# A change to a kernel

A Trainium2 kernel in Tile for eight cores. Each change is traced through the code before it is run; then its result is given, and at the end why.

## The inputs

From the reference program:

~~~python
D_MODEL = 1024
BATCH = 1
SEQ = 512
DEPTH = 1
HEAD_DIM = 64
POOL_WINDOWS = (2, 4, 8, 16)
POOL_WIDTH = D_MODEL // 4
POOL_GROUP = POOL_WIDTH // len(POOL_WINDOWS)
RWKV_WIDTH = 3 * D_MODEL // 8
RWKV_HEADS = RWKV_WIDTH // HEAD_DIM
DECAY_LORA = 64
ICLR_LORA = 64
GATE_LORA = 128
VRES_LORA = 32
RWKV_GN_EPS = 64e-5
RWKV_COLS = 3 * RWKV_WIDTH + DECAY_LORA + ICLR_LORA + GATE_LORA
MLSTM_WIDTH = D_MODEL - POOL_WIDTH - RWKV_WIDTH
MLSTM_HEADS = MLSTM_WIDTH // HEAD_DIM
MLSTM_CONV = 4
MLSTM_CHUNK = 64
MLSTM_COLS = 4 * MLSTM_WIDTH + 2 * MLSTM_HEADS
D_MIX = POOL_WIDTH + RWKV_WIDTH + MLSTM_WIDTH
D_IN = POOL_WIDTH + RWKV_COLS + MLSTM_COLS
N_EXPERTS = 32
TOP_K = 4
D_FF = D_MODEL
SWIGLU_LIMIT = 7.0
SWIGLU_ALPHA = 1.702
MOE_BLOCK = 256
LN_EPS = 1e-5
DEEPNORM_ALPHA = (2 * DEPTH) ** 0.25
DEEPNORM_BETA = (8 * DEPTH) ** -0.25
kernel_name = 'hybrid_pool_rwkv7_mlstm_moe_deepnorm'
F32 = jnp.float32
~~~

The reference program's inputs, by name, type and shape, before any split over the cores:

~~~text
x: bfloat16 [1, 512, 1024]
w_in: bfloat16 [1, 1024, 3212]
pool_w: bfloat16 [1, 4, 64, 64]
pool_scale: bfloat16 [1, 256]
rwkv_mu: bfloat16 [1, 1408]
rwkv_w0: bfloat16 [1, 384]
rwkv_w2: bfloat16 [1, 64, 384]
rwkv_a0: bfloat16 [1, 384]
rwkv_a2: bfloat16 [1, 64, 384]
rwkv_g2: bfloat16 [1, 128, 384]
rwkv_kk_scale: bfloat16 [1, 384]
rwkv_ka: bfloat16 [1, 384]
rwkv_rk: bfloat16 [1, 6, 64]
rwkv_lnx_g: bfloat16 [1, 384]
rwkv_lnx_b: bfloat16 [1, 384]
rwkv_v0: bfloat16 [0, 384]
rwkv_v1: bfloat16 [0, 1024, 32]
rwkv_v2: bfloat16 [0, 32, 384]
mlstm_conv_w: bfloat16 [1, 4, 768]
mlstm_conv_b: bfloat16 [1, 768]
mlstm_b_i: bfloat16 [1, 6]
mlstm_b_f: bfloat16 [1, 6]
mlstm_norm_g: bfloat16 [1, 384]
w_out: bfloat16 [1, 1024, 1024]
ln1_g: bfloat16 [1, 1024]
ln1_b: bfloat16 [1, 1024]
router_w: bfloat16 [1, 1024, 32]
router_b: bfloat16 [1, 32]
w_gate_up: bfloat16 [1, 32, 1024, 2048]
b_gate_up: bfloat16 [1, 32, 2048]
w_down: bfloat16 [1, 32, 1024, 1024]
b_down: bfloat16 [1, 32, 1024]
ln2_g: bfloat16 [1, 1024]
ln2_b: bfloat16 [1, 1024]
~~~

## The kernel

This version passes the check below. Parts that the changes do not touch are left out, as marked.

~~~python
import ml_dtypes
import numpy as np
import concourse.bass as bass
import concourse.tile as tile
from concourse import mybir
A = mybir.AluOpType
AF = mybir.ActivationFunctionType
F32 = mybir.dt.float32
BF = mybir.dt.bfloat16
ALPHA = 2.0 ** 0.25
CAP = 128
GROUPS = [list(range(8))]
def input_shard_spec():
    ax = ("core_a", "core_b", "hbm")
    return {
        "w_gate_up": (None, ax, None, None),
        "w_down": (None, ax, None, None),
        "b_gate_up": (None, ax, None),
    }
def _consts():
    p = np.arange(128)
    q, r = p // 64, p % 64
# ... lines 23 to 34 left out
    cols["iota"] = np.tile(np.arange(CAP)[None, :], (128, 1))
    cols["caus"] = le
    cols["rst"] = np.tile((np.arange(256) % 64 != 0)[None, :], (128, 1))
# ... lines 38 to 43 left out
    def pack(d, dt):
        off, o = {}, 0
        for k, v in d.items():
            off[k] = (o, v.shape[1])
            o += v.shape[1]
        return off, np.concatenate([np.asarray(v, np.float32) for v in d.values()], 1).astype(dt)
# ... lines 50 to 59 left out
def kernel(tc, ins, outs, dbg=None):
    nc = tc.nc
    mm = nc.tensor.matmul
    act = nc.scalar.activation
    dve, pool_e, sc = nc.vector, nc.gpsimd, nc.scalar
# ... lines 65 to 69 left out
    rc_d = nc.inline_tensor(rc, name="c_rc")
    def dump(name, ap):
        if dbg is not None and dbg.get("name") == name:
            nc.gpsimd.dma_start(out=dbg["out"](ap), in_=ap)
    ctxs = []
    def openp(name, space="sb", bufs=1, **kw):
        g = (tc.sbuf_pool if space == "sb" else tc.psum_pool)(name=name, bufs=bufs, **kw)
        ctxs.append(g)
        return g, g.__enter__()
# ... lines 79 to 82 left out
    def ps(name, dt=F32):
        return psp.tile([128, 512 if dt == F32 else 1024], dt, name=name, tag="ps")
    def bcast(ap, shape):
        return ap.to_broadcast(shape)
    cb = per.tile([128, ba.shape[1]], BF, name="cb")
    cf = per.tile([128, fa.shape[1]], F32, name="cf")
    def C(k):
        o, n = bo[k]
        return cb[:, o:o + n]
    def CF(k):
        o, n = fo[k]
        return cf[:, o:o + n]
    yall = per.tile([128, 8, 64], BF, name="yall")
    allh = per.tile([128, 4, 2, 512], BF, name="allh")
    gm = per.tile([128, 4, 4], F32, name="gm")
    hf = per.tile([128, 512], F32, name="hf")
    hb = per.tile([128, 512], BF, name="hb")
    lnp = per.tile([128, 4, 512], BF, name="lnp")
    rb = per.tile([128, 32], BF, name="rb")
    bgu_r = per.tile([64, 128], BF, name="bgu_r")
    bgu = per.tile([128, 64], F32, name="bgu")
    bgu1 = per.tile([128, 64], F32, name="bgu1")
    bdn = per.tile([32, 1024], BF, name="bdn")
    gT = per.tile([32, 64], BF, name="gT")
    prjA = wp.tile([128, 8192], BF, name="wgu", tag="wgu", bufs=6)
    prjB = wp.tile([128, 8192], BF, name="wgu", tag="wgu", bufs=6)
# ... lines 109 to 113 left out
    wo = wp.tile([128, 8, 1024], BF, name="wdn", tag="wdn", bufs=1)
    mixg, mx = openp("mix")
    tpg, tp = openp("tmp", bufs=2)
    pw = mx.tile([64, 138], BF, name="pw")
    cw = mx.tile([128, 5], BF, name="cw")
    mugd = mx.tile([128, 1], BF, name="mugd")
    bif = mx.tile([128, 2], BF, name="bif")
    rows = mx.tile([128, 3, 64], BF, name="rows")
    w2bd = mx.tile([128, 2, 128], BF, name="w2bd")
    g2 = mx.tile([128, 64], BF, name="g2")
    pwt = mx.tile([128, 2, 64], BF, name="pwt")
    psc = mx.tile([128, 2], BF, name="psc")
    rct = mx.tile([128, 2, 64], F32, name="rct")
    xr = mx.tile([128, 512], BF, name="xr")
    rwb = mx.tile([128, 8, 32], BF, name="rwb")
    lnr = mx.tile([16, 128], BF, name="lnr")
    w_in = ins["w_in"]
    ld = nc.sync.dma_start
    la = nc.scalar.dma_start
    lg_ = nc.gpsimd.dma_start
# ... lines 134 to 140 left out
    def wsl(o, n, dyn):
        src = w_in[0, :, bass.ds(h * dyn + o, n)] if dyn else w_in[0, :, o:o + n]
        return src.rearrange("(k p) n -> p k n", p=128)
    ld(out=Wh[:, :, 192:448], in_=wsl(R0 + 1152, 256, 0))
    for c0, o in ((64, R0 + 384), (0, R0), (128, R0 + 768)):
        ld(out=Wh[:, :, c0:c0 + 64], in_=wsl(o, 64, 64))
    with nc.allow_non_contiguous_dma(reason="gate columns"):
        ld(out=Wg, in_=wsl(Q0 + 1536, 12, 0))
    for i in (2, 3, 0, 1):
        ld(out=Wh[:, :, 448 + 64 * i:512 + 64 * i], in_=wsl(Q0 + 384 * i, 64, 64))
    ld(out=Wp[:], in_=wsl(0, 256, 0))
    def hsl(name):
        return ins[name][0, bass.ds(h * 64, 64)].unsqueeze(1)
    with nc.allow_non_contiguous_dma(reason="small params"):
        la(out=pw[:, 3:5], in_=ins["rwkv_mu"][0, 1152:1280].rearrange("(g c) -> c g", g=2))
        la(out=pw[:, 10:74], in_=ins["rwkv_w2"][0, :, bass.ds(h * 64, 64)])
        la(out=pw[:, 74:138], in_=ins["rwkv_a2"][0, :, bass.ds(h * 64, 64)])
        la(out=cb[:, 128:], in_=cb_d[:, 128:])
        mu3 = ins["rwkv_mu"][0, 0:1152].rearrange("(g c) -> g c", g=3)[:, bass.ds(h * 64, 64)]
        lg_(out=pw[:, 0:3], in_=mu3.rearrange("g c -> c g"))
        lg_(out=pw[:, 5:6], in_=hsl("rwkv_w0"))
        lg_(out=pw[:, 6:7], in_=hsl("rwkv_a0"))
        lg_(out=pw[:, 7:8], in_=hsl("rwkv_kk_scale"))
        lg_(out=pw[:, 8:9], in_=hsl("rwkv_ka"))
        lg_(out=pw[:, 9:10], in_=ins["rwkv_rk"][0, bass.ds(h, 1), :].rearrange("a c -> c a"))
        lg_(out=mugd[:], in_=ins["rwkv_mu"][0, 1280:1408].unsqueeze(1))
        for j, n in enumerate(("mlstm_b_i", "mlstm_b_f")):
            lg_(out=bif[:, j:j + 1], in_=ins[n][0, bass.ds(h, 1)].partition_broadcast(128))
        for j in range(2):
            lg_(out=cw[64 * j:64 * j + 64, 0:4], in_=ins["mlstm_conv_w"][0, :, bass.ds(h * 64 + 384 * j, 64)].rearrange("t c -> c t"))
            lg_(out=cw[64 * j:64 * j + 64, 4:5], in_=ins["mlstm_conv_b"][0, bass.ds(h * 64 + 384 * j, 64)].unsqueeze(1))
    def late_loads():
        ld(out=cf[:], in_=cf_d[:, :])
        for g in range(2):
            ld(out=pwt[64 * g:64 * g + 64, :, :], in_=ins["pool_w"][0, g:4:2, :, :].rearrange("j c d -> c j d"))
        ld(out=rct[:], in_=rc_d[bass.ds(pid, 1), :, :].rearrange("a p (j t) -> p (a j) t", j=2))
        with nc.allow_non_contiguous_dma(reason="small params"):
            ld(out=psc[:], in_=ins["pool_scale"][0, :].rearrange("(j c) -> c j", j=2))
        ld(out=g2[:], in_=ins["rwkv_g2"][0, :, bass.ds(h * 64, 64)])
        for j, n in enumerate(("rwkv_lnx_g", "rwkv_lnx_b", "mlstm_norm_g")):
            ld(out=rows[:, j, :], in_=ins[n][0, bass.ds(h * 64, 64)].partition_broadcast(128))
    smalls = []
    def later_loads():
        def ld(**kw):
            smalls.append(kw)
        ld(out=rwb[:], in_=ins["router_w"][0, :, :].rearrange("(k p) e -> p k e", p=128))
        for j, n in enumerate(("ln1_g", "ln1_b")):
            ld(out=lnr[8 * j:8 * j + 8, :], in_=ins[n][0, :].rearrange("(k p) -> k p", p=128))
        ld(out=rb[:], in_=ins["router_b"][0, :].partition_broadcast(128))
        for dh in range(2):
            ld(out=xr[64 * dh:64 * dh + 64, :], in_=ins["x"][0, bass.ds(pid * 64, 64), 512 * dh:512 * dh + 512])
        for j, n in enumerate(("ln1_g", "ln1_b", "ln2_g", "ln2_b")):
            for dh in range(2):
                ld(out=lnp[64 * dh:64 * dh + 64, j, :], in_=ins[n][0, 512 * dh:512 * dh + 512].partition_broadcast(64))
        ld(out=bgu_r[:], in_=ins["b_gate_up"][0, :, :].rearrange("e (b f) -> (e b) f", f=128))
        ld(out=bdn[:], in_=ins["b_down"][0, :, :])
    wgu, wdn, wld = [None] * 4, [None] * 4, []
    depth = [6]
    def wdma(out, in_):
        i = nc.sync.dma_start(out=out, in_=in_)
        if len(wld) >= 6:
            tc.add_manual_dep(i.ins, wld[-depth[0]].ins.name, mybir.DependencyInfo(mybir.DependencyClass.Sync, mybir.DependencyReason.DATA), reason="throttle")
        wld.append(i)
        if smalls:
            nc.sync.dma_start(**smalls.pop(0))
    def load_gu(e):
        wgu[e] = []
        src = ins["w_gate_up"][0, e, :, :].rearrange("(k p) (t q n) -> p k t q n", p=128, t=2, q=2)
        for q in range(2):
            t = wp.tile([128, 8192], BF, name="wgu", tag="wgu", bufs=6)
            w = t[:].rearrange("p (k t n) -> p k t n", k=8, t=2)
            wgu[e].append(w)
            for k in range(0, 8, 2):
                for t_ in range(2):
                    wdma(w[:, k:k + 2, t_, :], src[:, k:k + 2, t_, q, :])
    def load_dn(e):
        t = wp.tile([128, 8, 1024], BF, name="wdn", tag="wdn", bufs=1) if e % 2 == 0 else wp2.tile([128, 8, 1024], BF, name="wdn", tag="wdn2")
        wdn[e] = t[:]
        src = ins["w_down"][0, e, :, :].rearrange("(k p) n -> p k n", p=128)
        for k in range(0, 8, 2):
            wdma(wdn[e][:, k:k + 2, :], src[:, k:k + 2, :])
# ... lines 222 to 230 left out
    man = tc.manual_schedule(engines={mybir.EngineType.Activation})
    f2 = lambda a: a.rearrange("p a b -> p (a b)")
    ident = C("ident")
    ALL = slice(0, 128)
    Hs = [slice(0, 64), slice(64, 128)]
    def t32(name, tag=None, dt=F32):
        return mx.tile([128, 4, 64], dt, name=name, tag=tag or name)
    def bdt(name, shape):
        t = mx.tile(shape, BF, name=name)
        dve.memset(t[:], 0.0)
        return t
    dve.memset(xT[:, :, 0:16], 0.0)
    w2bd_z = dve.memset(w2bd[:], 0.0)
    Vbd, Bbd, Kbd, RKbd = (bdt(n, [128, 4, 128]) for n in ("Vbd", "Bbd", "Kbd", "RKbd"))
    ARbd = bdt("ARbd", [128, 4, 2, 128])
    eps = mx.tile([128, 4], F32, name="eps")
    for j, v in enumerate((64e-5, 1e-5, 1.0, float(15 * np.log(2.0)))):
        dve.memset(eps[:, j:j + 1], v)
    epl = per.tile([128, 1], F32, name="epl")
    cnt_ = per.tile([1, 4], mybir.dt.int32, name="cnt")
    ovf_ = per.tile([1, 1], mybir.dt.int32, name="ovf")
    dve.memset(epl[:], 1e-5)
    Va = mx.tile([128, 4, 65], BF, name="Va")
    dve.memset(Va[:, :, 64:65], 1.0)
    man.__enter__()
    nc.scalar.preload_act_table_set("exp_and_others")
    n_ev = 0
    for b in range(4):
        for kh in range(2):
            pt = ps("xt", BF)
            for k4 in range(4):
                k = kh * 4 + k4
                nc.tensor.transpose(pt[:, k4 * 128:(k4 + 1) * 128], x_sb[:, b, k * 128:(k + 1) * 128], ident)
            dst = xT[:, kh * 4:kh * 4 + 4, 16 + 128 * b:144 + 128 * b]
            src = pt[:, 0:512].rearrange("p (k t) -> p k t", k=4)
            if n_ev % 2:
                sc.copy(dst, src)
            else:
                dve.tensor_copy(dst, src)
            n_ev += 1
    pp = ps("par")
    mm(pp[:, 0:138], lhsT=C("dup")[0:64, :], rhs=pw[:], start=True, stop=True)
    par = mx.tile([128, 10], F32, name="par")
    dve.tensor_copy(par[:], pp[:, 0:10])
    for g in range(2):
        sc.copy(w2bd[Hs[g], :, Hs[g]], pp[Hs[g], 10:138].rearrange("p (j n) -> p j n", j=2))
    par2 = mx.tile([128, 10], F32, name="par2")
    dve.tensor_scalar(par2[:], par[:], -1.0, 1.0, op0=A.mult, op1=A.add)
    hpar = mx.tile([128, 10], F32, name="hpar")
    dve.tensor_scalar(hpar[:], par[:], 0.5, None, op0=A.mult)
    kab = mx.tile([128, 1], F32, name="kab")
    dve.tensor_scalar(kab[:], par[:, 8:9], -0.5, 1.0, op0=A.mult, op1=A.add)
    def win(k, s, n, w, stride=128):
        a = xT[:, k, s:s + w]
        return bass.AP(a.tensor, a.offset, [list(a.ap[0]), [stride, n], [1, w]])
    def proj_par(c0, name):
        pt = ps(name)
        v = pt[:, 0:260].rearrange("p (n w) -> p n w", n=4)
        for k in range(8):
            for q in range(2):
                mm(v[64 * q:64 * q + 64], lhsT=Wh[:, k, c0:c0 + 64], rhs=win(k, 15 + 64 * q, 4, 65), start=k == 0, stop=k == 7)
        return v
    def mix(v, i, out_list):
        t = tp.tile([128, 4, 64], F32, name="mixt", tag="mixt")
        act(t[:], v[:, :, 0:64], AF.Copy, scale=par[:, i:i + 1])
        for (o, s) in out_list:
            dve.scalar_tensor_tensor(o, v[s, :, 1:65], par2[s, i:i + 1], t[s], op0=A.mult, op1=A.add)
    wdp = proj_par(192, "wd")
    adp = proj_par(256, "ad")
    wdm = t32("wdm", dt=BF)
    mix(wdp, 3, [(wdm[:], ALL)])
    adm = t32("adm", dt=BF)
    mix(adp, 4, [(adm[:], ALL)])
    thb = t32("thb", dt=BF)
    act(thb[:], wdm[:], AF.Tanh)
    kp = proj_par(64, "k")
    zp = ps("zp")
    mm(zp[:, 256:512], lhsT=w2bd[:, 1, :], rhs=f2(adm[:]), start=True, stop=True, skip_group_check=True)
    mm(zp[:, 0:256], lhsT=w2bd[:, 0, :], rhs=f2(thb[:]), start=True, stop=True, skip_group_check=True)
    tw, ta = t32("tw"), t32("ta")
    act(f2(tw[:]), zp[:, 0:256], AF.Tanh, scale=0.5, bias=hpar[:, 5:6])
    act(f2(ta[:]), zp[:, 256:512], AF.Tanh, scale=0.5, bias=hpar[:, 6:7])
    km = t32("km")
    mix(kp, 1, [(km[:], ALL)])
    lw = t32("lw")
    cdec = -0.5 * float(np.exp(-0.5))
    dve.tensor_scalar(lw[:], tw[:], cdec, cdec, op0=A.mult, op1=A.add)
    G = t32("G")
    dve.tensor_tensor_scan(f2(G[:]), C("rst"), f2(lw[:]), 0.0, op0=A.mult, op1=A.add)
    Gm1 = t32("Gm1", "tw")
    pool_e.tensor_tensor(Gm1[:], G[:], lw[:], op=A.subtract)
    sqk = t32("sqk", dt=BF)
    act(sqk[:], km[:], AF.Square, scale=par[:, 7:8])
    rp = proj_par(0, "r")
    vp = proj_par(128, "v")
    sp_ = ps("ssum")
    mm(sp_[:, 0:256], lhsT=C("obd"), rhs=f2(sqk[:]), start=True, stop=True)
    kq = t32("kq")
    pool_e.tensor_scalar(kq[:], ta[:], hpar[:, 8:9], kab[:], op0=A.mult, op1=A.add)
    ssm = t32("ssm", "lw")
    rm = t32("rm")
    eP, eN, ePm = t32("eP"), t32("eN"), t32("ePm")
    mix(rp, 0, [(rm[:], ALL)])
    mix(vp, 2, [(Vbd[s, :, s], s) for s in Hs])
    dve.tensor_scalar(f2(ssm[:]), sp_[:, 0:256], 1e-24, None, op0=A.max)
    cwf = mx.tile([128, 5], F32, name="cwf")
    pool_e.tensor_copy(cwf[:], cw[:])
    gdp = mx.tile([128, 2], F32, name="gdp")
    pool_e.tensor_copy(gdp[:, 0:1], mugd[:])
    pool_e.tensor_scalar(gdp[:, 1:2], mugd[:], -1.0, 1.0, op0=A.mult, op1=A.add)
    sgd = mx.tile([128, 512], BF, name="sgd")
    def gate_proj(hf_):
        gp = ps("gd")
        for k in range(8):
            mm(gp[:, 0:257], lhsT=Wh[:, k, 320:448], rhs=xT[:, k, 15 + 256 * hf_:272 + 256 * hf_], start=k == 0, stop=k == 7)
        return gp
    def gate_gen(hf_):
        gp = gps[hf_]
        gt = tp.tile([128, 256], F32, name="gt", tag="mixt")
        act(gt[:], gp[:, 0:256], AF.Copy, scale=gdp[:, 0:1])
        dve.scalar_tensor_tensor(gt[:], gp[:, 1:257], gdp[:, 1:2], gt[:], op0=A.mult, op1=A.add)
        yield
        act(gt[:], gt[:], AF.Tanh, scale=0.5)
        pool_e.tensor_scalar(sgd[:, 256 * hf_:256 * hf_ + 256], gt[:], 0.5, 0.5, op0=A.mult, op1=A.add)
        yield
    QTm = mx.tile([64, 512], BF, name="QTm")
    KTm = mx.tile([64, 512], BF, name="KTm")
    def conv_proj(hf_):
        qp = ps("qk")
        for k in range(8):
            mm(qp[:, 0:259], lhsT=Wh[:, k, 448:576], rhs=xT[:, k, 13 + 256 * hf_:272 + 256 * hf_], start=k == 0, stop=k == 7)
        return qp
    def conv_gen(hf_):
        qp = qps[hf_]
        u = tp.tile([128, 256], F32, name="cu", tag="cu")
        act(u[:], qp[:, 0:256], AF.Identity, scale=cwf[:, 0:1], bias=cwf[:, 4:5])
        for i in range(1, 4):
            dve.scalar_tensor_tensor(u[:], qp[:, i:i + 256], cwf[:, i:i + 1], u[:], op0=A.mult, op1=A.add)
            if i == 2:
                yield
        yield
        eu = tp.tile([128, 256], F32, name="eu", tag="cu")
        act(eu[:], u[:], AF.Tanh, scale=0.5)
        for d, s in ((QTm, Hs[0]), (KTm, Hs[1])):
            dve.scalar_tensor_tensor(d[:, 256 * hf_:256 * hf_ + 256], eu[s], 1.0, u[s], op0=A.add, op1=A.mult)
        yield
    for g in range(2):
        pool_e.tensor_copy(Wh[:, :, 704 + g:705 + g], Wg[:, :, bass.ds(h + 6 * g, 1)])
    so = t32("so")
    gif = mx.tile([128, 2, 4], F32, name="gif")
    biff = mx.tile([128, 2], F32, name="biff")
# ... lines 382 to 399 left out
    kkn = t32("kkn")
    dve.scalar_tensor_tensor(kkn[:], km[:], par[:, 7:8], ssm[:], op0=A.mult, op1=A.mult)
    bb = t32("bb")
    dve.scalar_tensor_tensor(bb[:], ta[:], 1.0, kkn[:], op0=A.add, op1=A.mult)
    for s in Hs:
        dve.scalar_tensor_tensor(ARbd[s, :, 0, s], kkn[s], -1.0, ePm[s], op0=A.mult, op1=A.mult)
        dve.scalar_tensor_tensor(Bbd[s, :, s], bb[s], 0.5, eN[s], op0=A.mult, op1=A.mult)
    pool_e.tensor_tensor(kq[:], km[:], kq[:], op=A.mult)
    for s in Hs:
        dve.tensor_tensor(ARbd[s, :, 1, s], rm[s], eP[s], op=A.mult)
        pool_e.tensor_tensor(Kbd[s, :, s], kq[s], eN[s], op=A.mult)
    ab = mx.tile([128, 4], F32, name="ab")
# ... lines 412 to 418 left out
    for j in range(2):
        act(so[:, 2 * j:2 * j + 2, :], v3s[j][:, :, 64:128], AF.Tanh, scale=0.5)
        sc.copy(Va[:, 2 * j:2 * j + 2, 0:64], v3s[j][:, :, 0:64])
    rmk = t32("rmk", "tw")
    pool_e.tensor_scalar(rmk[:], rm[:], par[:, 9:10], None, op0=A.mult)
    for s in Hs:
        pool_e.tensor_tensor(RKbd[s, :, s], rmk[s], kq[s], op=A.mult)
    for b_ in range(4):
# ... lines 427 to 429 left out
    Yc = mx.tile([128, 4, 128], BF, name="Yc")
    nst = mx.tile([128, 2, 4, 6], F32, name="nst")
    nmv = mx.tile([128, 2, 4, 2], F32, name="nmv")
    nrs = mx.tile([128, 2, 4], F32, name="nrs")
    def stats(y, p, j):
        dve.bn_stats(nst[:, j, p, :], y)
        dve.bn_aggr(nmv[:, j, p, :], nst[:, j, p, :])
    def rstd(j, p0, p1):
        act(nrs[:, j, p0:p1], nmv[:, j, p0:p1, 1], AF.Ln, bias=eps[:, j:j + 1])
        act(nrs[:, j, p0:p1], nrs[:, j, p0:p1], AF.Exp, scale=-0.5)
    def pool_gen():
        xo = mx.tile([128, 8, 80], BF, name="xo")
        pool_e.tensor_copy(xo[:], xT[:, :, bass.ds(pid * 64, 80)])
        yield
        pu = ps("pu")
        for j in range(2):
            for k in range(8):
                mm(pu[:, 80 * j:80 * j + 80], lhsT=Wp[:, k, 128 * j:128 * j + 128], rhs=xo[:, k, :], start=k == 0, stop=k == 7, skip_group_check=True)
        u0 = mx.tile([128, 2, 80], F32, name="u0")
        sc.copy(u0[:].rearrange("p a b -> p (a b)"), pu[:, 0:160])
        s2 = mx.tile([128, 2, 80], F32, name="s2")
        s4 = mx.tile([128, 2, 80], F32, name="s4")
        s8 = mx.tile([128, 80], F32, name="s8")
        s16 = mx.tile([128, 80], F32, name="s16")
        pool_e.tensor_tensor(s2[:, :, 1:80], u0[:, :, 1:80], u0[:, :, 0:79], op=A.add)
        pool_e.tensor_tensor(s4[:, :, 3:80], s2[:, :, 3:80], s2[:, :, 1:78], op=A.add)
        yield
        pool_e.tensor_tensor(s8[:, 7:80], s4[:, 1, 7:80], s4[:, 1, 3:76], op=A.add)
        pool_e.tensor_tensor(s16[:, 15:80], s8[:, 15:80], s8[:, 7:72], op=A.add)
        dp = mx.tile([128, 2, 64], F32, name="dp")
        for j, g, srcw in ((0, 0, s2[0:64, 0, 16:80]), (0, 1, s4[64:128, 0, 16:80]), (1, 0, s8[0:64, 16:80]), (1, 1, s16[64:128, 16:80])):
            pool_e.tensor_tensor(dp[Hs[g], j, :], srcw, rct[Hs[g], j, :], op=A.mult)
        yield
        dpb = mx.tile([128, 2, 64], BF, name="dpb")
        pool_e.tensor_tensor(dpb[:], dp[:], u0[:, :, 16:80], op=A.subtract)
        pscf = mx.tile([128, 2], F32, name="pscf")
        pool_e.tensor_copy(pscf[:], psc[:])
        dpb_t[:] = [dpb, pscf]
        yield
    dpb_t = []
    def pool_fin():
        dpb, pscf = dpb_t
        py = ps("py")
        for j in range(2):
            for g in range(2):
                mm(py[Hs[g], 64 * j:64 * j + 64], lhsT=pwt[Hs[g], j, :], rhs=dpb[Hs[g], j, :], start=True, stop=True, skip_group_check=True)
        for j in range(2):
            act(yP[:, j, :], py[:, 64 * j:64 * j + 64], AF.Copy, scale=pscf[:, j:j + 1])
    yP = mx.tile([128, 2, 64], BF, name="yP")
    def ml_gen():
        lf = mx.tile([128, 4], F32, name="lf")
        dve.scalar_tensor_tensor(lf[:], gif[:, 1, :], 0.0, ab[:], op0=A.min, op1=A.subtract)
        pF = ps("pF")
        mm(pF[:, 0:4], lhsT=CF("triinc"), rhs=lf[:], start=True, stop=False, skip_group_check=True)
        for j in range(3):
            mm(pF[:, j + 1:4], lhsT=CF("onesf"), rhs=lf[:, j:j + 1].to_broadcast([128, 3 - j]), start=False, stop=j == 2, skip_group_check=True)
        yield
        Ft = mx.tile([128, 4], F32, name="Ft")
        dve.tensor_copy(Ft[:], pF[:, 0:4])
        beta = mx.tile([128, 4], F32, name="beta")
        dve.tensor_tensor(beta[:], gif[:, 0, :], Ft[:], op=A.subtract)
        dg = mx.tile([128, 4, 128], F32, name="dg", tag="t2k")
        for j in range(4):
            act(dg[:, j, :], CF("identf"), AF.Copy, scale=beta[:, j:j + 1])
        yield
        pB = ps("pB")
        for j in range(4):
            mm(pB[:, 128 * j:128 * j + 128], lhsT=CF("onesf"), rhs=dg[:, j, :], start=True, stop=True, skip_group_check=True)
        yield
        mu = mx.tile([128, 512], F32, name="mu", tag="t2kz")
        for j in range(2):
            dve.tensor_tensor_scan(mu[:, 256 * j:256 * j + 256], C("ones")[:, 0:1].to_broadcast([128, 256]), pB[:, 256 * j:256 * j + 256], mu[:, 255:256] if j else 0.0, op0=A.mult, op1=A.max)
        pU = mu
        yield
        pmt = mx.tile([128, 4], F32, name="pmt")
        ed = mx.tile([128, 4, 128], F32, name="ed", tag="t2k")
        for j in range(4):
            dve.scalar_tensor_tensor(ed[:, j, :], mu[:, 128 * j:128 * j + 128], 1.0, CF("identf"), op0=A.mult, op1=A.mult, accum_out=pmt[:, j:j + 1])
        yield
        emt = mx.tile([128, 4], F32, name="emt")
        dve.tensor_tensor(emt[:], Ft[:], pmt[:, 0:4], op=A.add)
        act(emt[:], emt[:], AF.Exp, scale=-1.0)
        Em = mx.tile([128, 4, 512], BF, name="Em")
        for j in range(4):
            dve.tensor_scalar(ed[:, j, :], pU[:, 128 * j:128 * j + 128], beta[:, j:j + 1], 0.0, op0=A.subtract, op1=A.max)
        yield
        edb = mx.tile([128, 4, 128], BF, name="edb")
        act(edb[:], ed[:], AF.Exp, scale=-1.0)
        yield
        for j in range(4):
            pool_e.tensor_tensor(Em[:, j, 128 * j:128 * j + 128], edb[:, j, :], C("caus"), op=A.mult)
            if j < 3:
                act(Em[:, j, 128 * j + 128:512], pU[:, 128 * j + 128:512], AF.Exp, scale=-1.0, bias=beta[:, j:j + 1])
                yield
        pN = ps("pN")
        for j in range(4):
            pt = ps("sc")
            n = 512 - 128 * j
            mm(pt[:, 0:n], lhsT=KTm[:, 128 * j:128 * j + 128], rhs=QTm[:, 128 * j:512], start=True, stop=True)
            yield
            dve.scalar_tensor_tensor(Em[:, j, 128 * j:512], pt[:, 0:n], 1.0 / 32.0, Em[:, j, 128 * j:512], op0=A.mult, op1=A.mult)
            yield
        for t in range(4):
            for s in range(t + 1):
                mm(pN[:, 65 * t:65 * t + 65], lhsT=Em[:, s, 128 * t:128 * t + 128], rhs=Va[:, s, :], start=(s == 0), stop=s == t, skip_group_check=True)
        n3 = pN[:, 0:260].rearrange("p (a b) -> p a b", a=4)
        yield
        dn = mx.tile([128, 4], F32, name="dn")
        act(dn[:], n3[:, :, 64], AF.Abs)
# ... lines 539 to 542 left out
        hm_t[0] = hm
        yield
        for p in range(4):
            stats(hm[:, p, :], p, 1)
        yield
        for p in range(4):
            dve.scalar_tensor_tensor(hm[:, p, :], hm[:, p, :], nmv[:, 1, p, 0:1], so[:, p, :], op0=A.subtract, op1=A.mult)
        yield
    def ml_fin():
        rstd(1, 0, 4)
        for p in range(2):
            pool_e.tensor_scalar(Yc[:, p, 64:128], hm_t[0][:, p, :], nrs[:, 1, p:p + 1], None, op0=A.mult)
    hm_t = [None]
    def side_gen():
        for g in (conv_gen(0), conv_gen(1), gate_gen(0), gate_gen(1), pool_gen()):
            yield from g
    ml, pg_ = ml_gen(), side_gen()
    def bg(n=1, which=None):
        for _ in range(n):
            try:
                next(which or ml)
            except StopIteration:
                pass
    man.__exit__(None, None, None)
    msk = cb[:, bo["mus"][0]:bo["mus"][0] + 256].unsqueeze(1)
    SB = mx.tile([128, 4, 256], BF, name="SB")
    SK = mx.tile([128, 4, 256], BF, name="SK")
# ... lines 570 to 572 left out
    N_ = tp.tile([128, 4, 128], BF, name="N_", tag="N_", bufs=1)
# ... lines 574 to 580 left out
    Vt = mx.tile([128, 4, 64], BF, name="Vt")
    Bt = mx.tile([128, 4, 128], BF, name="Bt")
    Kt = mx.tile([128, 4, 128], BF, name="Kt")
    pt = ps("vt")
    for p in range(4):
        mm(pt[:, 64 * p:64 * p + 64], lhsT=Vbd[:, p, :], rhs=C("i2"), start=True, stop=True, skip_group_check=True)
    sc.copy(f2(Vt[:]), pt[:, 0:256])
    for j in range(2):
        pt = ps("scK")
# ... lines 590 to 598 left out
    R = tp.tile([128, 4, 128], BF, name="R", tag="R")
# ... lines 600 to 602 left out
    def tmaj(T, S):
        pt = ps("tt")
        for p in range(4):
            mm(pt[:, 128 * p:128 * p + 128], lhsT=S[:, p, :], rhs=ident, start=True, stop=True, skip_group_check=True)
        sc.copy(f2(T[:]), pt[:])
    for lv in range(6):
        if lv < 5:
# ... lines 610 to 617 left out
        if lv < 5:
            nn = tp.tile([128, 2, 4, 128], BF, name="nn", tag="NN")
            sc.copy(nn[:, :, 0:2, :], pq[0][:].rearrange("p (a b c) -> p a b c", a=2, b=2))
            if lv % 2:
                sc.copy(nn[:, :, 2:4, :], pq[1][:].rearrange("p (a b c) -> p a b c", a=2, b=2))
            else:
                dve.tensor_copy(nn[:, :, 2:4, :], pq[1][:].rearrange("p (a b c) -> p a b c", a=2, b=2))
            curNT, curN = nn[:, 0], nn[:, 1]
        R = tp.tile([128, 4, 128], BF, name="R", tag="R")
# ... lines 627 to 633 left out
        if lv == 3:
# ... lines 635 to 639 left out
            PL = mx.tile([64, 8], F32, name="PL")
            dve.tensor_copy(PL[:], pL[0:64, 0:8])
            bon = mx.tile([128, 4], F32, name="bon")
            dve.tensor_copy(bon[:], pL[:, 16:20])
        if lv == 0:
            plr = ps("lnT", BF)
            nc.tensor.transpose(plr[:, 0:16], lnr[:], ident[0:16, 0:16])
            lnT = mx.tile([128, 2, 8], F32, name="lnT")
            dve.tensor_copy(lnT[:].rearrange("p a b -> p (a b)"), plr[:, 0:16])
            rwg = mx.tile([128, 8, 2, 32], F32, name="rwg")
# ... lines 650 to 661 left out
    MT = mx.tile([64, 4, 128], BF, name="MT")
    QT = mx.tile([64, 4, 128], BF, name="QT")
    St = mx.tile([64, 8, 64], BF, name="St")
    def s_terms(c):
        p, q = c // 2, c % 2
        mm(pS[0:64, 64 * c:64 * c + 64], lhsT=Bt[:, p, 64 * q:64 * q + 64], rhs=R[:, p, 64:128], start=False, stop=c == 0, skip_group_check=True)
    def s_step(c):
        p, q = c // 2, c % 2
        if c > 0:
            mm(pS[0:64, 64 * c:64 * c + 64], lhsT=MT[:, p, 64 * q:64 * q + 64], rhs=St[:, c, :], start=False, stop=True, skip_group_check=True)
        dve.tensor_scalar(St[:, c + 1, :], pS[0:64, 64 * c:64 * c + 64], PL[:, 4 * q + p:4 * q + p + 1], None, op0=A.mult)
# ... lines 673 to 679 left out
    for p in range(4):
        o = slice(128 * p, 128 * p + 128)
        mm(pM[0:64, o], lhsT=C("i2"), rhs=ident, start=True, stop=False, skip_group_check=True)
        mm(pM[0:64, o], lhsT=R[:, p, 0:64], rhs=Bt[:, p, :], start=False, stop=True, skip_group_check=True)
# ... lines 684 to 711 left out
    def y_step(c):
        p, q = c // 2, c % 2
        mm(pY[64 * q:64 * q + 64, 64 * p:64 * p + 64], lhsT=QT[:, p, 64 * q:64 * q + 64], rhs=St[:, c, :], start=False, stop=True, skip_group_check=True)
    def y_pair(p):
        y = pY[:, 64 * p:64 * p + 64]
        stats(y, p, 0)
        rstd(0, p, p + 1)
        dve.scalar_tensor_tensor(yt1[:, p, :], y, nmv[:, 0, p, 0:1], G1[:, p, :], op0=A.subtract, op1=A.mult)
        dve.scalar_tensor_tensor(Yc[:, p, 0:64], yt1[:, p, :], nrs[:, 0, p:p + 1], bv[:, p, :], op0=A.mult, op1=A.add)
# ... lines 721 to 745 left out
    OE = mybir.EngineType
    lman = tc.manual_schedule(engines={OE.PE, OE.Activation, OE.DVE})
    lman.__enter__()
    def warm(n, rhs):
        t = ps("warm")
        for _ in range(n):
            mm(t[:], lhsT=ident, rhs=rhs, start=True, stop=True, skip_group_check=True)
    pm = ps("pm")
    def out_proj(ks):
        for k in ks:
            for dh in range(2):
                l = yP[:, k, :] if k < 2 else yall[:, k - 2, :]
                mm(pm[64 * dh:64 * dh + 64, :], lhsT=l, rhs=wo[:, k, 512 * dh:512 * dh + 512], start=k == 0, stop=k == 7)
    yT = mx.tile([128, 8, 64], BF, name="yT")
# ... lines 760 to 767 left out
    rsb = mx.tile([64, 64], F32, name="rsb")
# ... lines 769 to 774 left out
    with tc.collective(replica_groups=GROUPS, shared_outs=[yall[:]], sems=1) as cc:
        inc = cc.remote_dma_broadcast_einops(yall[:], yT[:], remote_sem=cc.sems[0], rearrange="R p S f -> S p R f")
        cc.wait_inc(cc.sems[0], inc, acquire=[yall[:]])
    out_proj(range(2, 8))
    z = mx.tile([128, 512], F32, name="z", tag="t2kz")
    dve.scalar_tensor_tensor(z[:], xr[:], ALPHA, pm[:], op0=A.mult, op1=A.add)
    def ln_stats(zt, pl, name):
        st = pl.tile([128, 6], F32, name=name + "s")
        mv = pl.tile([128, 4], F32, name=name + "m")
        dve.bn_stats(st[:], zt[:])
        dve.bn_aggr(mv[:, 0:2], st[:])
        dve.scalar_tensor_tensor(mv[:, 2:3], mv[:, 0:1], mv[:, 0:1], mv[:, 1:2], op0=A.mult, op1=A.add)
        pa = ps(name + "p")
        mm(pa[:, 0:3], lhsT=CF("avg"), rhs=mv[:, 0:3], start=True, stop=True)
        ms = pl.tile([128, 4], F32, name=name + "q")
        dve.tensor_copy(ms[:, 0:3], pa[:, 0:3])
        dve.scalar_tensor_tensor(ms[:, 3:4], ms[:, 0:1], ms[:, 0:1], ms[:, 2:3], op0=A.mult, op1=A.subtract)
        nv = pl.tile([128, 2], F32, name=name + "v")
        act(nv[:, 0:1], ms[:, 3:4], AF.Ln, scale=-1.0, bias=epl[:])
        act(nv[:, 1:2], nv[:, 0:1], AF.Exp, scale=-0.5)
        return ms, nv
    pt = ps("hT")
    for j in range(4):
        nc.tensor.transpose(pt[:, 128 * j:128 * j + 128], z[:, 128 * j:128 * j + 128], CF("identf"))
    hT = mx.tile([128, 4, 128], F32, name="hT", tag="t2k")
    sc.copy(f2(hT[:]), pt[:])
    ms, nv = ln_stats(z, mx, "l1")
    plg = ps("plg")
    for dh in range(2):
        for j in range(4):
            mm(plg[0:64, 0:32], lhsT=hT[:, j, 64 * dh:64 * dh + 64], rhs=rwg[:, dh * 4 + j, 0, :], start=(dh == 0 and j == 0), stop=(dh == 1 and j == 3))
    dve.scalar_tensor_tensor(z[:], z[:], ms[:, 0:1], lnp[:, 0, :], op0=A.subtract, op1=A.mult)
    dve.scalar_tensor_tensor(hb[:], z[:], nv[:, 1:2], lnp[:, 1, :], op0=A.mult, op1=A.add)
    zb = [ps("zb") for j in range(6)]
    for j in (4, 5, 0):
        act(zb[j][:], cf[:], AF.Copy, scale=0.0)
    warm(8, cb[:, 0:512])
    with tc.collective(replica_groups=GROUPS, shared_outs=[allh[:], gm[:]], sems=2) as cc:
        def send_h(dh):
            return cc.remote_dma_broadcast_einops(allh[:, :, dh, :], hb[64 * dh:64 * dh + 64, :], remote_sem=cc.sems[0], repeat="R (p i) f -> S (R p) i f", sizes={"p": 16})
        inc = send_h(0) + send_h(1)
        lg = mx.tile([64, 32], F32, name="lg")
        dve.scalar_tensor_tensor(lg[:], rsb[:, 0:32], ms[0:64, 0:1], plg[0:64, 0:32], op0=A.mult, op1=A.add)
        dve.scalar_tensor_tensor(lg[:], lg[:], nv[0:64, 1:2], rsb[:, 32:64], op0=A.mult, op1=A.add)
        t8 = mx.tile([64, 8], F32, name="t8")
        dve.max(t8[:], lg[:])
        nm = mx.tile([64, 1], F32, name="nm")
        dve.tensor_scalar(nm[:], t8[:, 0:1], -1.0, None, op0=A.mult)
        ge = mx.tile([64, 32], F32, name="ge")
        act(ge[:], lg[:], AF.Exp, bias=nm[:])
        gs = mx.tile([64, 2], F32, name="gs")
        dve.scalar_tensor_tensor(ge[:], lg[:], t8[:, 3:4], ge[:], op0=A.is_ge, op1=A.mult, accum_out=gs[:, 0:1])
        dve.reciprocal(gs[:, 1:2], gs[:, 0:1])
        gt_ = mx.tile([64, 32], F32, name="gt_")
        gt_i = dve.tensor_scalar(gt_[:], ge[:], gs[:, 1:2], None, op0=A.mult)
        dump("gt", gt_[:])
        ig = cc.remote_dma_broadcast_einops(gm[:], gt_[:], remote_sem=cc.sems[1], rearrange="R (p i) (S e) -> S (R p) i e", sizes={"p": 16})
        pt = ps("gT")
        nc.tensor.transpose(pt[0:32, 0:64], gt_[:], CF("identf")[0:64, 0:64])
        sc.copy(gT[:], pt[0:32, 0:64])
        pt = ps("bg", BF)
        nc.tensor.transpose(pt[:, 0:64], bgu_r[:], ident[0:64, 0:64])
        dve.tensor_copy(bgu[:], pt[:, 0:64])
        dve.tensor_scalar(bgu1[:], bgu[:], 1.0, None, op0=A.add)
        dve.scalar_tensor_tensor(hf[:], z[:], nv[:, 1:2], lnp[:, 1, :], op0=A.mult, op1=A.add)
        nc.scalar.preload_act_table_set("sigmoid_and_others")
        for j in (1, 2, 3):
            act(zb[j][:], cf[:], AF.Copy, scale=0.0)
        warm(6, cb[:, 0:512])
        lman.__exit__(None, None, None)
        cc.wait_inc(cc.sems[1], ig, acquire=[gm[:]])
        cc.wait_inc(cc.sems[0], inc, acquire=[allh[:]])
    for g_ in (tpg, mixg):
        g_.__exit__(None, None, None)
# ... lines 849 to 852 left out
    tc.add_manual_dep(wld[first + 2].ins, gt_i.ins.name, mybir.DependencyInfo(mybir.DependencyClass.Sync, mybir.DependencyReason.DATA), reason="exchange first")
    _, mp = openp("moe")
    M = mp.tile([128, 4, 4], BF, name="M")
    dve.tensor_scalar(M[:], gm[:], 0.0, None, op0=A.is_gt)
    gmb = mp.tile([128, 4, 4], BF, name="gmb")
    dve.tensor_copy(gmb[:], gm[:])
    pr = ps("pr")
    f3 = lambda a: a.rearrange("p a b -> p (a b)")
    for i in range(4):
        mm(pr[:, 16:20], lhsT=C("ones"), rhs=M[:, i, :], start=i == 0, stop=i == 3, skip_group_check=True)
# ... lines 863 to 865 left out
    pos = mp.tile([128, 16], F32, name="pos")
# ... lines 867 to 873 left out
    yov = mp.tile([128, 2, 1024], BF, name="yov")
# ... lines 875 to 878 left out
    def load_reg():
        e = len(regs)
        v = pe.value_load(cnt[0:1, e:e + 1], min_val=1, max_val=CAP)
        sr = pe.shape_register(e)
        pe.move_shape([sr], [[(1, v)]])
        regs.append(sr)
    P = mp.tile([128, 4, 4, CAP], BF, name="P", tag="P")
    xe = mp.tile([128, 4, 8, CAP], BF, name="xe", tag="xe")
    PT = mp.tile([128, 4, 4, 128], BF, name="PT")
    gc = mp.tile([128, 4], F32, name="gc")
    def slots(e):
        for i in range(4):
            dve.tensor_scalar(P[:, e, i, :], C("iota"), pos[:, 4 * i + e:4 * i + e + 1], None, op0=A.is_equal)
    def gather(e):
        shp = lambda a: a.shape_from_register(regs[e])
        for dh in range(2):
            pt = zb[4 + dh]
            for j in range(4):
                for i in range(4):
                    mm(shp(pt[:, 128 * j:128 * j + 128]), lhsT=allh[:, i, dh, j * 128:j * 128 + 128], rhs=shp(P[:, e, i, :]), start=i == 0, stop=i == 3, skip_group_check=True)
            d_ = xe[:, e, 4 * dh:4 * dh + 4, :].rearrange("p a b -> p (a b)")
            if dh:
                sc.copy(d_, pt[:])
            else:
                dve.tensor_copy(d_, pt[:])
    def selt(e):
        pt = ps("ptr", BF)
        for i in range(4):
            nc.tensor.transpose(pt[:, 128 * i:128 * i + 128], P[:, e, i, :], ident)
        sc.copy(f3(PT[:, e, :, :]), pt[:, 0:512])
    def gates():
        pg2 = ps("gc")
        for e in range(4):
            for i in range(4):
                mm(pg2[:, e:e + 1], lhsT=P[:, e, i, :], rhs=gmb[:, i, e:e + 1], start=i == 0, stop=i == 3, skip_group_check=True)
        dve.tensor_copy(gc[:], pg2[:, 0:4])
    oe = mp.tile([128, 4, 1024], BF, name="oe")
    _, ep = openp("ex", bufs=2)
    acs = [None] * 4
    def gu(e, qd):
        w = wgu[e][qd]
        if qd == 0:
            acs[e] = ep.tile([128, 8, CAP], BF, name="ac", tag="ac")
        pgl, pli = zb[2 * qd], zb[2 * qd + 1]
        for t_, pt_ in enumerate((pgl, pli)):
            for u in range(4):
                for k in range(8):
                    mm(pt_[:, 128 * u:128 * u + 128].shape_from_register(regs[e]), lhsT=w[:, k, t_, 128 * u:128 * u + 128], rhs=xe[:, e, k, :].shape_from_register(regs[e]), start=k == 0, stop=k == 7, skip_group_check=True)
        g = ep.tile([128, 4, 128], F32, name="g", tag="g", bufs=1)
        l = ep.tile([128, 4, 128], F32, name="l", tag="l", bufs=1)
        lb = ep.tile([128, 4, 128], BF, name="lb", tag="lb", bufs=1)
        sg = ep.tile([128, 4, 128], F32, name="sg", tag="sg", bufs=1)
        for u in range(4):
            b = 16 * e + 4 * qd + u
            dve.tensor_scalar(g[:, u, :], pgl[:, 128 * u:128 * u + 128], bgu[:, b:b + 1], 7.0, op0=A.add, op1=A.min)
        act(sg[:], g[:], AF.Sigmoid, scale=1.702)
        for u in range(4):
            b = 16 * e + 8 + 4 * qd + u
            act(l[:, u, :], pli[:, 128 * u:128 * u + 128], AF.Identity, bias=bgu1[:, b:b + 1])
        dve.tensor_scalar(lb[:], l[:], 8.0, -6.0, op0=A.min, op1=A.max)
        gb = ep.tile([128, 4, 128], BF, name="gb", tag="gb", bufs=1)
        dve.tensor_tensor(gb[:], g[:], sg[:], op=A.mult)
        dve.tensor_tensor(acs[e][:, 4 * qd:4 * qd + 4, :], lb[:], gb[:], op=A.mult)
    oT = [None] * 4
    def down(e):
        oT[e] = ep.tile([128, 8, CAP], BF, name="oT", tag="oT", bufs=1)
        for hf_ in range(2):
            po = zb[4 + hf_]
            for n in range(4):
                c0 = 512 * hf_ + 128 * n
                for f in range(8):
                    mm(po[:, 128 * n:128 * n + 128].shape_from_register(regs[e]), lhsT=wdn[e][:, f, c0:c0 + 128], rhs=acs[e][:, f, :].shape_from_register(regs[e]), start=f == 0, stop=f == 7, skip_group_check=True)
            d_ = f3(oT[e][:, 4 * hf_:4 * hf_ + 4, :])
            if hf_:
                dve.tensor_copy(d_, po[:])
            else:
                sc.copy(d_, po[:])
    def down_t(e):
        pt = ps("oTt", BF)
        for n in range(8):
            nc.tensor.transpose(pt[:, 128 * n:128 * n + 128], oT[e][:, n, :], ident)
        act(oe[:, e, 0:512], pt[:, 0:512], AF.Copy, scale=gc[:, e:e + 1])
        if e == 3:
            dve.tensor_scalar(oe[:, e, 512:1024], pt[:, 512:1024], gc[:, e:e + 1], None, op0=A.mult)
        else:
            act(oe[:, e, 512:1024], pt[:, 512:1024], AF.Copy, scale=gc[:, e:e + 1])
    slots(0)
    load_reg()
    gather(0)
    load_reg()
    for e in range(1, 4):
        slots(e)
    pool_e.tensor_scalar(yov[:].rearrange("p a b -> p (a b)"), P[:, 0:4, :, :].rearrange("p a b c -> p (a b c)"), 0.0, None, op0=A.mult)
    gu(0, 0)
    gates()
    gather(1)
    gu(0, 1)
    load_gu(3)
    selt(0)
    selt(1)
    rov = nc.values_load(ovf[0:1, 0:1], engines=(OE.PE, OE.Activation, OE.DVE, OE.SP), min_val=0, max_val=512)
    for e in range(1, 4):
        gu(e, 0)
        if e > 1:
            down_t(e - 2)
        if e < 3:
            load_reg()
            gather(e + 1)
        gu(e, 1)
        if e == 1:
            selt(2)
            selt(3)
        down(e - 1)
        if e < 3:
            load_dn(e + 1)
    pys = {(0, 0): zb[0], (1, 0): zb[1], (2, 0): zb[2], (3, 0): zb[3], (0, 1): zb[4], (1, 1): zb[5], (2, 1): zb[0], (3, 1): zb[1]}
    def comb(i, dh, es):
        fs = slice(512 * dh, 512 * dh + 512)
        for e in es:
            mm(pys[i, dh][:], lhsT=PT[:, e, i, :], rhs=oe[:, e, fs], start=e == 0, stop=e == 3, skip_group_check=True)
# ... lines 999 to 1004 left out
    for i in (0, 1, 3):
        comb(i, 0, (2,) if i < 2 else (0, 1, 2))
    for i in range(2):
        comb(i, 1, (0, 1, 2))
    pman.__exit__(None, None, None)
    with tc.If(rov > CAP):
        xa = wp.tile([128, 8192], BF, name="wgu", tag="wgu", bufs=6)
        hTo = xa[:, 0:4096].rearrange("p (k t) -> p k t", k=8)
        aco = xa[:, 4096:8192].rearrange("p (k t) -> p k t", k=8)
        wt = wp.tile([128, 8192], BF, name="wgu", tag="wgu", bufs=6)
        w = wt[:].rearrange("p (k t n) -> p k t n", k=8, t=2)
        wd_ = wp.tile([128, 8, 1024], BF, name="wdn", tag="wdn", bufs=1)
        p0, p1 = ps("ov0"), ps("ov1")
        g = ep.tile([128, 512], F32, name="g", tag="g", bufs=1)
        l = ep.tile([128, 512], F32, name="l", tag="l", bufs=1)
        sg = ep.tile([128, 512], F32, name="sg", tag="sg", bufs=1)
        to = ep.tile([128, 2, 512], BF, name="oT", tag="oT", bufs=1)
        gov = mp.tile([128, 16], F32, name="gov")
# ... lines 1023 to 1027 left out
        for e in range(4):
            src = ins["w_gate_up"][0, e, :, :].rearrange("(k p) (t q n) -> p k t q n", p=128, t=2, q=2)
            for q in range(2):
                for k in range(8):
                    ld(out=w[:, k, :, :], in_=src[:, k, :, q, :])
                for u in range(4):
                    for t_, pt_ in enumerate((p0, p1)):
                        for k in range(8):
                            mm(pt_[:], lhsT=w[:, k, t_, 128 * u:128 * u + 128], rhs=hTo[:, k, :], start=k == 0, stop=k == 7)
# ... lines 1037 to 1043 left out
            for i in range(4):
                gv = gov[:, 4 * i + e:4 * i + e + 1]
                for dh in range(2):
                    fs = slice(512 * dh, 512 * dh + 512)
                    po = p0 if dh == 0 else p1
                    for f in range(8):
                        mm(po[:], lhsT=aco[:, f, 128 * i:128 * i + 128], rhs=wd_[:, f, fs], start=f == 0, stop=f == 7)
                    if i < 2:
                        dve.tensor_scalar(to[:, dh, :], po[:], gv, None, op0=A.mult)
                        mm(pys[i, dh][:], lhsT=ident, rhs=to[:, dh, :], start=False, stop=False, skip_group_check=True)
                    else:
                        dve.scalar_tensor_tensor(yov[:, i - 2, fs], po[:], gv, yov[:, i - 2, fs], op0=A.mult, op1=A.add)
    pman = tc.manual_schedule(engines={mybir.EngineType.PE})
    pman.__enter__()
    yp = mp.tile([128, 4, 1024], BF, name="yp", tag="xe")
    rcv = mp.tile([128, 8, 512], BF, name="rcv", tag="xe2")
    with tc.collective(replica_groups=GROUPS, shared_outs=[rcv[:]], sems=2) as cc:
        for dh in range(2):
            fs = slice(512 * dh, 512 * dh + 512)
            for i in (0, 2, 1, 3):
                comb(i, dh, (3,) if dh == 0 or i < 2 else (0, 1, 2, 3))
                if i < 2:
                    yp_i = sc.copy(yp[:, i, fs], pys[i, dh][:])
                else:
                    dve.tensor_tensor(yp[:, i, fs], pys[i, dh][:], yov[:, i - 2, fs], op=A.add)
            inc = cc.remote_dma_broadcast_einops(rcv[64 * dh:64 * dh + 64, :, :], yp[:, :, fs], remote_sem=cc.sems[dh], rearrange="R (S p) i f -> S (p i) R f", sizes={"p": 16})
        for dh in range(2):
            cc.wait_inc(cc.sems[dh], inc, acquire=[rcv[64 * dh:64 * dh + 64, :, :]])
    pz = ps("pz")
    for dh in range(2):
        mm(pz[64 * dh:64 * dh + 64, :], lhsT=gT[:], rhs=bdn[:, 512 * dh:512 * dh + 512], start=True, stop=False, skip_group_check=True)
    pd = ps("pd")
    for r in range(10):
        mm(pd[:], lhsT=ident, rhs=oe[:, r % 4, 0:512], start=True, stop=True, skip_group_check=True)
    for r in range(8):
        mm(pz[:], lhsT=ident, rhs=rcv[:, r, :], start=False, stop=r == 7, skip_group_check=True)
    pman.__exit__(None, None, None)
    man = tc.manual_schedule(engines={mybir.EngineType.Activation})
    man.__enter__()
    pl_i = nc.scalar.preload_act_table_set("natural_log_exp_and_others")
    tc.add_manual_dep(pl_i.ins, yp_i.ins.name, mybir.DependencyInfo(mybir.DependencyClass.Sync, mybir.DependencyReason.DATA), reason="table after the last sums")
    z2 = mp.tile([128, 512], F32, name="z2", tag="P")
    dve.scalar_tensor_tensor(z2[:], hf[:], ALPHA, pz[:], op0=A.mult, op1=A.add)
    ob = mp.tile([128, 512], BF, name="ob")
    ms, nv = ln_stats(z2, mp, "l2")
    man.__exit__(None, None, None)
    dve.scalar_tensor_tensor(z2[:], z2[:], ms[:, 0:1], lnp[:, 2, :], op0=A.subtract, op1=A.mult)
    dve.scalar_tensor_tensor(ob[:], z2[:], nv[:, 1:2], lnp[:, 3, :], op0=A.mult, op1=A.add)
    fin = mp.tile([128, 8, 512], BF, name="fin", tag="xe")
    with tc.collective(replica_groups=GROUPS, shared_outs=[fin[:]], sems=2) as cc:
        for dh in range(2):
            s_ = slice(64 * dh, 64 * dh + 64)
            inc = cc.remote_dma_broadcast_einops(fin[s_], ob[s_], remote_sem=cc.sems[dh], repeat="R p f -> S p R f")
        for dh in range(2):
            s_ = slice(64 * dh, 64 * dh + 64)
            cc.wait_inc(cc.sems[dh], inc, acquire=[fin[s_]])
            o_ = outs[0][0, :, 512 * dh:512 * dh + 512].rearrange("(r t) f -> t r f", r=8)
            (nc.sync if dh else nc.scalar).dma_start(out=o_, in_=fin[s_])
    for g_ in reversed(ctxs):
        g_.__exit__(None, None, None)
~~~

## The check

Each version is built for the chip and then run in the instruction-level simulator with its race detector on. The run must end, and the outputs must be finite and agree with the reference within bounds. A version can fail by a data race, a semaphore race, a deadlock, NaN or inf, wrong values, a read of memory that it has not written, or a refusal by the build. The simulator fills memory that was never written with NaN and refuses most reads of bytes that still belong to an earlier tile. Tile gives a tile its slot at its first write; tiles of one tag take their slots in the order in which the code first writes them, while other ready work may be reordered; a deadlock over slots is found when the kernel is built.

## Change 1, to the kernel above

~~~diff
--- before.py
+++ after.py
@@ -268,18 +268,6 @@
             else:
                 dve.tensor_copy(dst, src)
             n_ev += 1
-    pp = ps("par")
-    mm(pp[:, 0:138], lhsT=C("dup")[0:64, :], rhs=pw[:], start=True, stop=True)
-    par = mx.tile([128, 10], F32, name="par")
-    dve.tensor_copy(par[:], pp[:, 0:10])
-    for g in range(2):
-        sc.copy(w2bd[Hs[g], :, Hs[g]], pp[Hs[g], 10:138].rearrange("p (j n) -> p j n", j=2))
-    par2 = mx.tile([128, 10], F32, name="par2")
-    dve.tensor_scalar(par2[:], par[:], -1.0, 1.0, op0=A.mult, op1=A.add)
-    hpar = mx.tile([128, 10], F32, name="hpar")
-    dve.tensor_scalar(hpar[:], par[:], 0.5, None, op0=A.mult)
-    kab = mx.tile([128, 1], F32, name="kab")
-    dve.tensor_scalar(kab[:], par[:, 8:9], -0.5, 1.0, op0=A.mult, op1=A.add)
     def win(k, s, n, w, stride=128):
         a = xT[:, k, s:s + w]
         return bass.AP(a.tensor, a.offset, [list(a.ap[0]), [stride, n], [1, w]])
@@ -297,6 +285,18 @@
             dve.scalar_tensor_tensor(o, v[s, :, 1:65], par2[s, i:i + 1], t[s], op0=A.mult, op1=A.add)
     wdp = proj_par(192, "wd")
     adp = proj_par(256, "ad")
+    pp = ps("par")
+    mm(pp[:, 0:138], lhsT=C("dup")[0:64, :], rhs=pw[:], start=True, stop=True)
+    par = mx.tile([128, 10], F32, name="par")
+    dve.tensor_copy(par[:], pp[:, 0:10])
+    for g in range(2):
+        sc.copy(w2bd[Hs[g], :, Hs[g]], pp[Hs[g], 10:138].rearrange("p (j n) -> p j n", j=2))
+    par2 = mx.tile([128, 10], F32, name="par2")
+    dve.tensor_scalar(par2[:], par[:], -1.0, 1.0, op0=A.mult, op1=A.add)
+    hpar = mx.tile([128, 10], F32, name="hpar")
+    dve.tensor_scalar(hpar[:], par[:], 0.5, None, op0=A.mult)
+    kab = mx.tile([128, 1], F32, name="kab")
+    dve.tensor_scalar(kab[:], par[:, 8:9], -0.5, 1.0, op0=A.mult, op1=A.add)
     wdm = t32("wdm", dt=BF)
     mix(wdp, 3, [(wdm[:], ALL)])
     adm = t32("adm", dt=BF)
@@ -491,6 +491,7 @@
         dg = mx.tile([128, 4, 128], F32, name="dg", tag="t2k")
         for j in range(4):
             act(dg[:, j, :], CF("identf"), AF.Copy, scale=beta[:, j:j + 1])
+        yield
         yield
         pB = ps("pB")
         for j in range(4):
@@ -966,10 +967,10 @@
     load_reg()
     gather(0)
     load_reg()
+    pool_e.tensor_scalar(yov[:].rearrange("p a b -> p (a b)"), xe[:, 0:2, :, :].rearrange("p a b c -> p (a b c)"), 0.0, None, op0=A.mult)
+    gu(0, 0)
     for e in range(1, 4):
         slots(e)
-    pool_e.tensor_scalar(yov[:].rearrange("p a b -> p (a b)"), P[:, 0:4, :, :].rearrange("p a b c -> p (a b c)"), 0.0, None, op0=A.mult)
-    gu(0, 0)
     gates()
     gather(1)
     gu(0, 1)
@@ -1087,17 +1088,20 @@
     ob = mp.tile([128, 512], BF, name="ob")
     ms, nv = ln_stats(z2, mp, "l2")
     man.__exit__(None, None, None)
-    dve.scalar_tensor_tensor(z2[:], z2[:], ms[:, 0:1], lnp[:, 2, :], op0=A.subtract, op1=A.mult)
-    dve.scalar_tensor_tensor(ob[:], z2[:], nv[:, 1:2], lnp[:, 3, :], op0=A.mult, op1=A.add)
     fin = mp.tile([128, 8, 512], BF, name="fin", tag="xe")
-    with tc.collective(replica_groups=GROUPS, shared_outs=[fin[:]], sems=2) as cc:
-        for dh in range(2):
-            s_ = slice(64 * dh, 64 * dh + 64)
-            inc = cc.remote_dma_broadcast_einops(fin[s_], ob[s_], remote_sem=cc.sems[dh], repeat="R p f -> S p R f")
-        for dh in range(2):
-            s_ = slice(64 * dh, 64 * dh + 64)
-            cc.wait_inc(cc.sems[dh], inc, acquire=[fin[s_]])
-            o_ = outs[0][0, :, 512 * dh:512 * dh + 512].rearrange("(r t) f -> t r f", r=8)
-            (nc.sync if dh else nc.scalar).dma_start(out=o_, in_=fin[s_])
+    with tc.collective(replica_groups=GROUPS, shared_outs=[fin[:]], sems=4) as cc:
+        dve.scalar_tensor_tensor(z2[:], z2[:], ms[:, 0:1], lnp[:, 2, :], op0=A.subtract, op1=A.mult)
+        pcs = [(c, dh) for c in range(2) for dh in range(2)]
+        ap = lambda t, c, dh: t[64 * dh:64 * dh + 64, 256 * c:256 * c + 256]
+        for n, (c, dh) in enumerate(pcs):
+            if dh == 0:
+                cs_ = slice(256 * c, 256 * c + 256)
+                dve.scalar_tensor_tensor(ob[:, cs_], z2[:, cs_], nv[:, 1:2], lnp[:, 3, cs_], op0=A.mult, op1=A.add)
+            inc = cc.remote_dma_broadcast_einops(fin[64 * dh:64 * dh + 64, :, 256 * c:256 * c + 256], ap(ob, c, dh), remote_sem=cc.sems[n], repeat="R p f -> S p R f")
+        for n, (c, dh) in enumerate(pcs):
+            f_ = fin[64 * dh:64 * dh + 64, :, 256 * c:256 * c + 256]
+            cc.wait_inc(cc.sems[n], inc, acquire=[f_])
+            o_ = outs[0][0, :, 512 * dh + 256 * c:512 * dh + 256 * c + 256].rearrange("(r t) f -> t r f", r=8)
+            (nc.sync if dh else nc.scalar).dma_start(out=o_, in_=f_)
     for g_ in reversed(ctxs):
         g_.__exit__(None, None, None)
~~~

### Trace

1. The diff, hunk by hunk.
- Hunks 1 and 2: the `par` block (PSUM tile `pp` of tag `ps`, SBUF `par`, `w2bd` diagonal blocks, `par2`, `hpar`, `kab`) moves from before `win` to after `wdp = proj_par(192, "wd")` and `adp = proj_par(256, "ad")`.
- Hunk 3: a second `yield` in `ml_gen` between the `dg` writes and `pB = ps("pB")`.
- Hunk 4: the zeroing of `yov` on GpSimd takes `xe[:, 0:2, :, :]` in place of `P[:, 0:4, :, :]`. It and `gu(0, 0)` now precede `slots(1..3)`.
- Hunk 5: the last collective goes from two pieces to four (`sems=4`). The two LayerNorm operations on `z2` and `ob` move inside it, and the second is cut into column halves of 256. `fin`, `ob` and `outs[0]` are indexed by (c, dh).

2. Hunks 1 and 2, names. Is `par` or `par2` used before it exists? `proj_par` uses only `ps`, `Wh`, `win` and `xT`. `mix` reads `par[:, i:i + 1]` and `par2[s, i:i + 1]` when called, and its first call, `mix(wdp, 3, ...)`, stands below the moved block. `hpar` is first read by the `tw` activation and `kab` by `kq`, both later. `w2bd` is first read by the `zp` matmuls, also later, and its zero fill `w2bd_z = dve.memset(w2bd[:], 0.0)` is earlier. All names and bytes are in place.

3. Hunks 1 and 2, PSUM slots. The first writes of tag `ps` now run eight `xt`, then `wd`, `ad`, `par`, instead of eight `xt`, then `par`, `wd`, `ad`. Can `par` wait on a slot that `wd` holds, while `wd` is only freed by `mix`, which needs `par`? The slot count is on a left-out line, but the code later holds six `zb` tiles and further `ps` tiles live together, so there are more than six slots. `wd`, `ad` and `par` need three, and the `xt` slots are freed by copies that do not need `par`. Activation is in manual order: `xt` copies, the two `w2bd` copies, then `mix`. The copies wait only on the `pp` matmul, so no cycle forms.

4. Hunk 3. `ml_gen` now takes one more `next` to finish. `dg` is written before both yields and read by the `pB` matmuls after them, so the data order is the same. Does the last portion, `hm` times `so`, still run before `ml_fin`? The calls of `bg` and the lines that drain `ml` are left out, so the printed text cannot close this. It stays a possibility without weight.

5. Hunk 4, shapes and engine. `yov` is [128, 2, 1024], which is 2048 elements per partition. `xe` is [128, 4, 8, CAP] with CAP = 128, so `xe[:, 0:2]` gives 2 * 8 * 128 = 2048. The old operand was 4 * 4 * 128 = 2048. Both operands are bf16 in SBUF, so GpSimd is allowed to use them; the Trainium skill bars that engine from PSUM, not SBUF. The instruction is legal.

6. Hunk 4, who writes those bytes? The sequence is now: `slots(0)`, `load_reg()`, `gather(0)`, `load_reg()`, the `yov` operation, `gu(0, 0)`, `slots(1..3)`, `gates()`, `gather(1)`. The only writer of `xe` among them is `gather(e)`, through `d_ = xe[:, e, 4 * dh:4 * dh + 4, :]`.
For e = 0, dh = 0 writes `xe[:, 0, 0:4, :]` and dh = 1 writes `xe[:, 0, 4:8, :]`. Expert 0's 1024 elements are therefore covered, and the copies take all 512 columns of `zb[4]` and `zb[5]`, which were zero-filled by `act(zb[j][:], cf[:], AF.Copy, scale=0.0)`. That half is finite.
For e = 1, `xe[:, 1, :, :]` is written by `gather(1)`, four statements after the `yov` operation.

7. Could something else fill `xe[:, 1]` first? From `xe = mp.tile([128, 4, 8, CAP], BF, name="xe", tag="xe")` to the `yov` operation every line is printed: `PT`, `gc`, the definitions of `slots`, `gather`, `selt`, `gates`, `oe`, pool `ex`, the definitions of `gu`, `down`, `down_t`, then the calls in step 6. No memset of `xe` is among them. The left-out lines near it come before the name exists, so they cannot write this tile.

8. Could scheduling put `gather(1)` ahead? The dependencies follow the order of the code: the `yov` operation reads `xe[:, 1]`, and `gather(1)` writes it later, so that pair is a write after a read. The write is made to wait for the read. The read therefore sees `xe[:, 1]` before any write on every schedule. The tile has its slot by then, since `gather(0)` wrote part of it.

9. What lies in those 1024 elements, 2 KiB per partition? Pool `moe` opens after `mixg` and `tpg` are exited, so it plausibly reuses space where `mix` tiles lay: bytes of an earlier tile, or NaN if never written. The factor 0.0 does not help, because NaN times 0.0 is NaN. If the read were let through, `yov[:, 1, :]`, the half fed by `xe[:, 1]`, would go into `yp[:, 3, fs]` by `dve.tensor_tensor(yp[:, i, fs], pys[i, dh][:], yov[:, i - 2, fs], op=A.add)`. The read itself comes first.

10. Hunk 4, the rest. `gu(0, 0)` needs `xe[:, 0]` and `regs[0]`, both ready. `gates()` reads `P[:, e]` for all four experts, after `slots(1..3)`. `gather(1)` reads `P[:, 1]` and `regs[1]`, set by the second `load_reg()`. The vector work of `gu(0, 0)` waits on matmuls issued before `gates()`, so the later `slots` do not close a cycle.

11. Hunk 5. The pieces are (0,0), (0,1), (1,0), (1,1). For c = 0 the `ob` columns 0 to 255 are written on all 128 partitions before the first two sends, and for c = 1 columns 256 to 511 before the last two. Outputs are 512 * dh + 256 * c, which gives starts 0, 512, 256, 768: all 1024 columns once. Each send has its own semaphore `cc.sems[0..3]`, and all four have the same shape, so the last `inc` fits each wait. Each store follows its own wait with `acquire=[f_]`. No fault shows here.

12. Weighing. The slot order, the four-piece collective and the moved `slots` close on printed lines; the drain of `ml` cannot be decided. The read of `xe[:, 1]` before `gather(1)` is certain on every schedule and comes before any effect on an output. The forecast is a failure by a read of bytes this tile has not yet written, with NaN in `yov` as the alternative appearance.

Verdict before the run: it reads memory that it has not written, or goes out of bounds (chance of passing: 3 in 100).

### Result

The version read memory that it had not written, or went out of bounds.

~~~text
concourse.bass_interp.WorkerFailure: Worker process crashed during simulation: 1 (exit code 1), 2 (exit code 1), 3 (exit code 1), 4 (exit code 1), 5 (exit code 1), 6 (exit code 1), 7 (exit code 1), 8 (exit code 1)
Worker 1 raised RuntimeError: Attempt to read data for sbuf tensor xe_1258 (id: 172) accessed memory that's potentially conflicting with
- so_474 (line 237, id: 80)
- gif_475 (line 380, id: 81)
- biff_476 (line 381, id: 82)
- kkn_554 (line 237, 
~~~

## Why change 1 failed

Another version passed the same check. Against the failing version:

~~~diff
--- before.py
+++ after.py
@@ -967,11 +967,11 @@
     load_reg()
     gather(0)
     load_reg()
-    pool_e.tensor_scalar(yov[:].rearrange("p a b -> p (a b)"), xe[:, 0:2, :, :].rearrange("p a b c -> p (a b c)"), 0.0, None, op0=A.mult)
     gu(0, 0)
     for e in range(1, 4):
         slots(e)
     gates()
+    pool_e.tensor_scalar(yov[:].rearrange("p a b -> p (a b)"), P[:].rearrange("p a b c -> p (a b c)"), 0.0, None, op0=A.mult)
     gather(1)
     gu(0, 1)
     load_gu(3)
~~~

The deciding rule is in the check above and in the message: most reads, this one among them, must find bytes their own tile has written. Change 1 gave the zeroing of `yov` the operand `xe[:, 0:2, :, :]` and left it ahead of `gather(1)`. Only `gather(0)` had run by then, and it fills `xe[:, 0]`. The other half, 8 * 128 = 1024 bf16 elements or 2 KiB per partition, is first written by `gather(1)`. That writer comes later in the code, so the write waits for the read on every schedule.

The message names `xe_1258` and, as the conflicting tiles, `so`, `gif`, `biff` and `kkn`, which belong to the exited pool `mix`. The reading instruction is not named, but it is the `yov` operation: it alone reads `xe[:, 1]` before `gather(1)`, and the passing version differs from the failing one in that operation alone.

The repair removes that line and zeroes `yov` from `P[:]` after all four `slots` calls: 4 * 4 * 128 = 2048 written elements of comparison results. This cures the fault. The passing kernel was protected by that same `P` operand after the same calls.

A chip would likely be harmed too (not run). The stale float32 bytes read as bf16 can form NaN or inf, which 0.0 does not clear, and `yov[:, 1, :]` is added into `yp[:, 3, fs]`.

The trace in hindsight. The forecast was right, for the right cause. Steps 6 to 8 decided it: only `gather(0)` precedes the read, every line between is printed, and the later write must wait. Step 9 named the earlier bytes as those of `mix` tiles, marked plausible; the message confirms it.

One word of step 3 is too strong: the `w2bd` copies do not wait "only" on the `pp` matmul, since they also follow the zero fill `w2bd_z` that step 2 names; this adds no cycle. Recounted: 2 * 8 * 128 = 2048, 2 KiB for the unwritten half, output starts 0, 512, 256 and 768.

Step 4 rested on the left-out calls of `bg`, and step 3 partly on a left-out slot count. The passing version keeps hunks 1 to 3, and the four-piece collective of step 11, so the simulator clears them. No second fault was named.

To carry over. When a multiply by 0.0 is used to zero a buffer and its source operand is swapped, check that every slice of the new source has been written before that line, since the old source's writers do not cover it.
